# A change to a kernel

A Trainium2 kernel in raw Bass. Each change is traced through the code before it is run; then its result is given, and at the end why.

## The inputs

From the reference program:

~~~python
D_MODEL = 1024
BATCH = 1
SEQ = 512
DEPTH = 1
GRID_W = 64
CTX_LEN = 256
EPS = 1e-6
NA_HEADS = 8
HEAD_DIM = 64
NA_WIDTH = NA_HEADS * HEAD_DIM
NA_ROWS = 8
NA_COLS = 16
ROPE_THETA = 10000.0
SSD_HEADS = 8
SSD_HEAD_DIM = 64
SSD_WIDTH = SSD_HEADS * SSD_HEAD_DIM
SSD_GROUPS = 2
SSD_STATE = 128
SSD_CONV = 3
SSD_CHUNK = 128
GN = SSD_GROUPS * SSD_STATE
XBC_WIDTH = SSD_WIDTH + 2 * GN
MIX_WIDTH = NA_WIDTH + SSD_WIDTH
IN_WIDTH = 3 * NA_WIDTH + SSD_WIDTH + XBC_WIDTH + 2 * SSD_HEADS
D_FF = 2816
FFN_CONV = 3
N_MIXERS = 2
ATT_Q_HEADS = 16
ATT_KV_HEADS = 4
ATT_GROUP = ATT_Q_HEADS // ATT_KV_HEADS
ATT_HEAD_DIM = 64
WINDOW = 128
ATT_BLOCK = 128
REL_BUCKETS = 32
REL_MAX_DIST = 128
RET_HEADS = 4
RET_QK_DIM = D_MODEL // RET_HEADS
RET_V_DIM = 2 * RET_QK_DIM
RET_CHUNK = 128
ROPE_BASE = 10000.0
FFN_HIDDEN = -(-8 * D_MODEL // (3 * 256)) * 256
_drawn_inputs = setup_inputs
def setup_inputs(seed=0):
    out = dict(first_inputs(seed))
    for name, value in second_inputs(seed + 1).items():
        if name != "x":
            out[name + "_2"] = value
    return out
def setup_inputs(seed=0):
    import zlib
    import numpy as np
    out = dict(_drawn_inputs(seed))
    spreads = {}
    factors = {'ctx': 17.372,
     'rpb': 7.085,
     'ssd_conv_b': 8.0,
     'ssd_d': 8.0,
     'ffn_conv_b': 8.0,
     'att_sink_2': 8.0,
     'mix_norm_pre_2': 4.493,
     'mix_norm_post_2': 3.291,
     'ffn_norm_pre_2': 3.019,
     'ffn_norm_post_2': 4.415,
     'c_ctx': 5.075}
    for name, (base, spread) in spreads.items():
        noise = np.random.default_rng([zlib.crc32(name.encode()), seed]).standard_normal(out[name].shape)
        drawn = base * np.exp(spread * noise) if base else spread * noise
        out[name] = __import__('jax').numpy.asarray(drawn.astype(out[name].dtype))
    for name, factor in factors.items():
        out[name] = (out[name] * factor).astype(out[name].dtype)
    return out
~~~

## The kernel

This version passes the check below. Parts that the changes do not touch are left out, as marked.

~~~python
from contextlib import ExitStack
import concourse.bass as bass
import numpy as np
from concourse import mybir
ALU = mybir.AluOpType
ACT = mybir.ActivationFunctionType
F32 = mybir.dt.float32
F32R = mybir.dt.float32r
AX_X = mybir.AxisListType.X
P = 128
D = 1024
DC = D // P
S = 512
CTX = 256
ROWS = 8
EPS = 1e-6
# ... lines 17 to 24 left out
BLK = 2048
# ... lines 26 to 33 left out
VARIANT = [0, 1, 1, 2]
VAR_AT = [16, 8, 0]
WT = 48
PCOL, _at = {}, 0
for _n, _w in [("norm1", 8), ("norm2", 8), ("final", 8), ("mixpre", 8), ("mixpost", 8), ("ffnpre", 8),
               ("ffnpost", 8), ("ssdnorm", 4), ("conv", 32), ("d", 4), ("fconv", 4 * FC), ("adab", 48),
               ("adab2", 48), ("cvec", 16), ("c2", 8), ("sink", 16), ("dtb", 1), ("alog", 1), ("relb", 16)]:
    PCOL[_n] = (_at, _w)
# ... lines 42 to 48 stand in the diff
ARENA = 28672
A_HCTX, A_ACC1, A_VT, A_VCT, A_XSCT, A_BCT = 0, 2048, 6144, 8192, 9216, 10240
A_KT, A_KCT, A_X, A_XST, A_BT, A_CT, A_COS, A_SIN, A_TMP = 10752, 12800, 13824, 17920, 19968, 20992, 22016, 22528, 23040
A_QT, A_ZT, A_CON2 = 13824, 25088, 15872
# ... lines 53 to 59 stand in the diff
        self.eng, self.sem, self.n, self.turn = eng, sem, 0, 0
    def __call__(self, ins):
        self.n += 1
        ins.then_inc(self.sem, 1)
        self.eng.wait_ge(self.sem, self.n + self.turn)
    def loop(self, i, per):
        self.turn, self.per, self.at = i * per, per, self.n
    def end(self, turns):
        assert self.n - self.at == self.per, (self.n - self.at, self.per)
        self.n, self.turn = self.at + self.per * turns, 0
def build(nc, T):
    es = ExitStack()
    with es:
        def sb(name, shape, dt=F32):
            return es.enter_context(nc.sbuf_tensor(name, shape, dt))
        def sem(name):
            return es.enter_context(nc.semaphore(name))
        ps = [es.enter_context(nc.psum_tensor(f"bank{i}", [P, 512], F32)) for i in range(8)]
# ... lines 78 to 83 left out
        arena = sb("arena", [P, ARENA])
# ... lines 85 to 87 left out
        small = sb("small", [P, 1024])
        cdec = sb("chunk_decay", [P, 96])
        ysq_buf = sb("y_squares", [P, S])
        def view(tensor, at, *dims):
            v = tensor[:, at:at + int(np.prod(dims))]
# ... lines 93 to 97 left out
        def view4(tensor, at, a, b, c):
            return tensor[:, at:at + a * b * c].rearrange("p (a b c) -> p a b c", b=b, c=c)
        def A(at, *dims):
            return view(arena, at, *dims)
        def par_(name, rows=P):
            return par[0:rows, PCOL[name][0]:PCOL[name][0] + PCOL[name][1]]
        def con_(name):
            return con[:, CCOL[name][0]:CCOL[name][0] + CCOL[name][1]]
        ident, trif, trib, ones = con_("ident"), con_("trif"), con_("trib"), con_("ones")
        conv = par_("conv").rearrange("p (t n) -> p t n", t=4)
        fconv = par_("fconv").rearrange("p (t n) -> p t n", t=4)
        silu_c, mod1, gain1 = view(small, 0, DC, 2), view(small, 16, 16, 2), view(small, 48, DC, 2)
        modb = view(small, 64, 32)
        gain2 = view(small, 96, DC)
        mod2 = view(small, 104, 48)
        silu_c2, gain3, gain4 = view(small, 152, DC), view(small, 160, DC), view(small, 168, DC)
        post1, post2 = view(small, 176, DC), view(small, 184, DC)
        neg_max, row_sum, row_inv, sink_e = (view(small, 192 + 16 * k, 16) for k in range(4))
        neg_a = small[0:16, 512:513]
        neg_sink, sink_in, ctx_top = view(small, 256, 16), view(small, 272, 16), view(small, 288, 16)
        dtok = view(small, 520, 6, 32)
        cscol = view(small, 712, 2, 48)
        tmp48 = view(small, 808, 2, 48)
        wend = view(small, 904, 2, 48)
        par_in, con_in, x_in, ctx_in, wdt_in, x_again, cs_in, con2_in = map(sem, (
            "par_in", "con_in", "x_in", "ctx_in", "wdt_in", "x_again", "cs_in", "con2_in"))
        raw_in = [sem(f"raw_in{s}") for s in range(2)]
        ada_in = [sem(f"ada_in{s}") for s in range(2)]
        row_in = [sem(f"row_in{s}") for s in range(4)]
        hi_done, lo_done = sem("hi_done"), sem("lo_done")
        half_used = sem("half_used")
        tile_free = sem("tile_free")
        z_done = sem("z_done")
        ctx_done, ctx_free = sem("ctx_done"), sem("ctx_free")
        silu_done, ada_used = sem("silu_done"), sem("ada_used")
        row_done, row_out, modt_done, mod_ready = sem("row_done"), sem("row_out"), sem("modt_done"), sem("mod_ready")
        dve_ch = sem("dve_chain")
        sq_done, sq_used, mean_done = sem("sq_done"), sem("sq_used"), sem("mean_done")
        xn_done, aff_done, h_low, hctx_ready = sem("xn_done"), sem("aff_done"), sem("h_low"), sem("hctx_ready")
        tap_done, tap_silu = sem("tap_done"), sem("tap_silu")
        dt_done, dt_act, dt_dve = sem("dt_done"), sem("dt_act"), sem("dt_dve")
        tr_done, tr_even, tr_odd = sem("tr_done"), sem("tr_even"), sem("tr_odd")
        col_done, modb_ready = sem("col_done"), sem("modb_ready")
        brow_done, brow_sb, brow_out, copies_out = sem("brow_done"), sem("brow_sb"), sem("brow_out"), sem("copies_out")
        bias_in, bias2_in = sem("bias_in"), sem("bias2_in")
        down_done, down_free = sem("down_done"), sem("down_free")
        low_chunks_read = sem("low_chunks_read")
        g_hi, g_split = sem("g_hi"), sem("g_split")
        out_ready, out_done = sem("out_ready"), sem("out_done")
        yn_done, xr_odd, out_odd = sem("yn_done"), sem("xr_odd"), sem("out_odd")
        at1 = {n: sem(f"att1_{n}") for n in ("zero", "scores", "top", "nmax", "probs", "rinv", "norm", "ptr", "pt", "pv", "ohi", "olo")}
        at2 = {n: sem(f"att2_{n}") for n in ("zero", "scores", "nmax", "probs", "sinkin", "sinke", "rinv", "norm",
                                              "ptr", "pt_act", "pt_dve", "pv", "ohi", "olo")}
        sd = {n: sem(f"ssd_{n}") for n in ("tr", "tok", "cs", "col", "wend", "xw", "st", "stf", "cb", "cbf", "bc",
                                           "dmin", "dexp", "e", "bcf", "m", "y", "yf", "yz", "sq", "mean", "root", "yn", "hi", "lo")}
        brow_dram = nc.dram_tensor("bias_rows", (16, 512), F32, kind="Internal").ap()
        copies_dram = nc.dram_tensor("bias_copies", (16, P, 512), F32, kind="Internal").ap()
# ... lines 155 to 161 stand in the diff
                                      A(A_CT, 2, S), A(A_ZT, 4, S))
        vkey, vctx, xtok, btok = A(A_VKEY, 8, 512), A(A_VCTX, 2, 512), A(A_XTOK, 6, 512), A(A_BTOK, 6, 256)
        cosT, sinT, tmp = A(A_COS, S), A(A_SIN, S), A(A_TMP, 4, 512)
        mask = ada[:, 3072:3840].rearrange("p (v r c) -> p v r c", v=3, r=8)
        bias_w = ada[:, 0:3072].rearrange("p (r h c) -> p r h c", h=NA_HEADS, r=8)
        dtrow = [arena[0:16, A_DTROW + 768 * k:A_DTROW + 768 * (k + 1)] for k in range(4)]
        onehot, negrow, brow = (arena[0:32, A_CON2:A_CON2 + 512], arena[0:16, A_CON2 + 512:A_CON2 + 1024],
                                arena[0:16, A_CON2 + 1024:A_CON2 + 1536])
        def load_ada(eng, src, c, off=0):
            eng.wait_ge(ada_used, c - 1 + off)
            s = c % 2
            eng.dma_start(ada[:, s * BLK:(s + 1) * BLK], src).then_inc(ada_in[s], 16)
        def load_block(sp, b, off=0, wait_pe=False):
            if b >= 2 or not isinstance(off, int):
                sp.wait_ge(lo_done, (b - 1) + off)
                if wait_pe:
                    sp.wait_ge(half_used, 2 * (b - 1))
            src = T["w"][bass.ds(b + off, 1)].rearrange("a p n -> p (a n)")
            sp.dma_start(w_raw[b % 2][:], src).then_inc(raw_in[b % 2], 16)
        def high(act, b, off=0):
            act.wait_ge(raw_in[b % 2], 16 * (b // 2 + 1) + off * 8)
            if b >= 2:
                act.wait_ge(half_used, 2 * (b - 1) + 2 * off)
            nc.scalar.activation(w_hi[b % 2][:], w_raw[b % 2][:], ACT.Copy).then_inc(hi_done, 1)
        def low(pool, b, off=0):
            pool.wait_ge(hi_done, b + 1 + off)
            if b >= 2:
                pool.wait_ge(half_used, 2 * (b - 1) + 2 * off)
            for q in range(4):
                part = slice(q * 512, q * 512 + 512)
                last = nc.gpsimd.tensor_tensor(w_lo[b % 2][:, part], w_raw[b % 2][:, part], w_hi[b % 2][:, part], ALU.subtract)
            last.then_inc(lo_done, 1)
        def chunk_products(b, ft, bank, k):
            hi, lo = (w[b % 2][:, :].rearrange("p (f k n) -> p f k n", f=2, k=DC) for w in (w_hi, w_lo))
            for m, (w, x) in enumerate(((hi, h_hi), (hi, h_lo), (lo, h_hi))):
                last = nc.tensor.matmul(bank[:, :], w[:, ft, k, :], x[:, k, :], start=k == 0 and m == 0, stop=k == DC - 1 and m == 2)
            return last
        def products(pe, b, ft, bank, off=0):
            if ft == 0:
                pe.wait_ge(lo_done, b + 1 + off)
            for k in range(DC):
                last = chunk_products(b, ft, bank, k)
# ... lines 204 to 222 left out
        def down_products(pe, b, off, gslot, first, last_block):
            pe.wait_ge(lo_done, b + 1 + off)
            hi, lo = (w[b % 2][:, :].rearrange("p (k f n) -> p k f n", k=2, f=DC) for w in (w_hi, w_lo))
            def product(k, f):
                for m, (w, x) in enumerate(((hi, h_hi), (hi, h_lo), (lo, h_hi))):
                    last = nc.tensor.matmul(ps[f][:, :], w[:, k, f, :], x[:, 2 * gslot + k, :], start=first and k == 0 and m == 0,
# ... lines 229 to 234 left out
                        b.then_inc(down_done, 1)
                    else:
                        a.then_inc(half_used, 1)
                        b.then_inc(half_used, 1)
            else:
                for k in range(2):
# ... lines 241 to 250 stand in the diff
                act.wait_ge(sq_used, k - 1)
            nc.scalar.activation(buf[:, k % 2, 0:n], src, ACT.Square).then_inc(sq_done, 1)
        def add_squares(dve, r, c, buf, n=S):
            k = 8 * r + c
            dve.wait_ge(sq_done, k + 1)
            if k:
                dve.wait_ge(sq_used, k)
# ... lines 258 to 260 left out
            if c == 0:
                nc.vector.tensor_copy(s, buf[:, k % 2, 0:n]).then_inc(sq_used, 1)
            else:
                nc.vector.tensor_tensor(s, s, buf[:, k % 2, 0:n], ALU.add).then_inc(sq_used, 1)
        def mean(pe, r, buf, bank, n=S):
            pe.wait_ge(sq_used, 8 * r + 8)
            s = buf[:, 2, 0:n] if r != 1 else tmp[:, 3, 0:n]
            for t in range(n // P):
                last = nc.tensor.matmul(ps[bank][:, t:t + 1], s[:, t * P:(t + 1) * P], con_("mean")[:, 0:1], start=True, stop=True)
            last.then_inc(mean_done, 1)
        def root(act, r, bank, n=S):
            act.wait_ge(mean_done, r + 1)
            nc.scalar.activation(rcol[r], ps[bank][:, 0:n // P], ACT.Sqrt, bias=con_("eps")).then_inc(root_done, 1)
        def scale_of(dve, r):
# ... lines 275 to 281 stand in the diff
            return last
        def affine(act, m, gain, shift, xn, hb):
            for c in range(DC):
                k = 8 * m + c
                act.wait_ge(xn_done, k + 1)
                src = xn[:, c % 2, :] if m else X[:, c, :]
                nc.scalar.activation(h_hi[:, c, :], src, ACT.Identity, bias=shift(c), scale=gain(c))
                if k >= 2:
                    act.wait_ge(h_low, k - 1)
                nc.scalar.activation(hb[:, c % 2, :], src, ACT.Identity, bias=shift(c),
                                     scale=gain(c)).then_inc(aff_done, 1)
        def normalise(dve, m, src, xn, hb, bank):
            for c in range(DC + 1):
                if c < DC:
# ... lines 296 to 298 left out
                    nc.vector.tensor_tensor(xn[:, c % 2, :], src[:, c, :], ps[bank][:, :], ALU.mult).then_inc(xn_done, 1)
# ... lines 300 to 303 left out
        SQ1, SQ2, SQF = A(A_TMP, 3, 512), A(A_SQ, 3, 512), view(ada, 0, 3, 512)
        HB1 = A(A_BT, 2, 512)
        XN2, HB2 = A(A_T, 2, 512), A(A_T + 1024, 2, 512)
        wdt_hi, wdt_lo = sb("w_dt_hi", [P, DC * 16], F32R), sb("w_dt_lo", [P, DC * 16], F32R)
        wdt_ready, hctx_scaled, xr_done, v2_done, v2_free, mod2_ready, wdt_h, vwin_ready = map(sem, (
            "wdt_ready", "hctx_scaled", "xr_done", "v2_done", "v2_free", "mod2_ready", "wdt_h", "vwin_ready"))
# ... lines 310 to 313 left out
        vwin = A(A_VWIN, 2, 4, 128)
# ... lines 315 to 322 left out
        for c in range(0, 6, 2):
            src = [(bT, k * 128) if k < 4 else (bcT, (k - 4) * 128) for k in (c, c + 1)]
            TR.append(([v[:, f, at:at + 128] for v, at in src for f in range(2)],
# ... lines 326 to 328 left out
        prob1, pt1 = [A(at, 512) for at in A_PROB], [A(at, 4, 256) for at in A_PT]
        def attention1_pe(pe):
# ... lines 331 to 338 left out
            def turn(G, odd):
# ... lines 340 to 343 left out
                for kb in range(4):
                    part = slice(kb * 128, (kb + 1) * 128)
# ... lines 346 to 367 left out
        def out1(G, odd):
            j, t = G // 4, G % 4
            rows, at = slice(64 * odd, 64 * odd + 64), 128 * odd
# ... lines 371 to 403 left out
        def attention1_dve(dve):
            s = at1
            def top(G, odd):
                j, t, u = G // 4, G % 4, 2 * G + odd
                local = ps[u % 3][:, 0:256].rearrange("p (r c) -> p r c", r=ROWS)
                at, col = VAR_AT[VARIANT[t]], slice(u % 16, u % 16 + 1)
                dve.wait_ge(s["scores"], u + 1)
                nc.vector.tensor_tensor(local, local, mask[:, VARIANT[t]], ALU.add).then_inc(s["top"], 1)
# ... lines 412 to 416 left out
            def inverse(G):
                two = slice(2 * G % 16, 2 * G % 16 + 2)
                dve.wait_ge(s["probs"], 2 * G + 2)
                nc.vector.reciprocal(row_inv[:, two], row_sum[:, two]).then_inc(s["rinv"], 1)
# ... lines 421 to 449 left out
        def attention2_pe(pe):
# ... lines 451 to 458 left out
            def turn(G, hq):
# ... lines 460 to 463 left out
                for kb in range(hi - lo):
                    part = slice(kb * 128, (kb + 1) * 128)
# ... lines 466 to 537 left out
        def attention2_dve(dve, link):
# ... lines 539 to 541 left out
            def top(G, hq):
                g, t, lo, hi = span2(G)
                u, w, off = 4 * G + hq, 128 * (hi - lo), (1 - (t - lo)) * 128
# ... lines 545 to 554 left out
            def inverse(G):
# ... lines 556 to 558 left out
                nc.vector.reciprocal(row_inv[:, four], row_sum[:, four]).then_inc(s["rinv"], 1)
# ... lines 560 to 641 left out
        def ssd_pe(pe):
# ... lines 643 to 682 left out
            def y_mean(c):
                pe.wait_ge(sd["sq"], c + 1)
                for f in range(4):
                    last = nc.tensor.matmul(ps[7][:, c:c + 1], y_sq[:, f, :], con_("mean512")[:, 0:1], start=f == 0, stop=f == 3)
                last.then_inc(sd["mean"], 1)
# ... lines 688 to 702 left out
        def ssd_act(act):
# ... lines 704 to 721 left out
            act.wait_ge(sd["mean"], 4)
            nc.scalar.activation(y_root, ps[7][:, 0:4], ACT.Sqrt, bias=con_("eps")).then_inc(sd["root"], 1)
# ... lines 724 to 726 left out
        def y_squares(act, c):
            act.wait_ge(sd["yz"], c + 1)
            if c:
                act.wait_ge(sd["mean"], c)
            nc.scalar.activation(y_sq, chunk_of(xsT, c), ACT.Square).then_inc(sd["sq"], 1)
        def ssd_dve(dve, link):
            for n in range(10):
# ... lines 734 to 741 left out
                if k:
                    nc.vector.tensor_tensor(new, new, ps[6 + d][:, :], ALU.add).then_inc(sd["stf"], 1)
# ... lines 744 to 771 left out
            def y_out(c):
                dve.wait_ge(sd["y"], c + 1)
                for f in range(4):
                    dst = xsT[:, f, c * 128:(c + 1) * 128]
# ... lines 776 to 791 left out
            nc.vector.reciprocal(y_root, y_root).then_inc(sd["root"], 1)
# ... lines 793 to 802 left out
        def _(sp):
# ... lines 804 to 850 left out
            sp.wait_ge(mod2_ready, 1)
            src = bass.AP(tensor=copies_dram.tensor, offset=P - 1, ap=[[511, P], [512 * P, QH], [1, 384]])
            sp.wait_ge(copies_out, 16)
            sp.dma_start(A(A2_BIAS, QH, 384), src).then_inc(bias2_in, 16)
# ... lines 855 to 868 left out
        def _(pool):
# ... lines 870 to 877 left out
            nc.gpsimd.memset(A(A_QT, 4096), 0.0).then_inc(at1["zero"], 1)
# ... lines 879 to 882 left out
            for f in range(DC):
                pool.wait_ge(sqf_done, f + 1)
                if f == 0:
                    nc.gpsimd.tensor_copy(SQF[:, 2, :], SQF[:, 0, :]).then_inc(sqf_used, 1)
                else:
                    pool.wait_ge(sqf_used, f)
                    nc.gpsimd.tensor_tensor(SQF[:, 2, :], SQF[:, 2, :], SQF[:, f % 2, :], ALU.add).then_inc(sqf_used, 1)
            nc.gpsimd.memset(A(A2_K, 4096), 0.0).then_inc(at2["zero"], 1)
# ... lines 891 to 894 left out
            def odd_sums(base, done):
                for f in range(1, DC, 2):
                    pool.wait_ge(yn_done, base + f + 1)
                    nc.gpsimd.tensor_tensor(XR[:, f, :], XR[:, f, :], YN[:, f, :], ALU.add).then_inc(done, 1)
# ... lines 899 to 903 left out
        def _(pe):
# ... lines 905 to 913 left out
            spread(pe, 0, 4).then_inc(scale_out, 1)
# ... lines 915 to 920 left out
            spread(pe, 1, 5, CTX).then_inc(scale_out, 1)
            def ctx_product(n, off=0):
                raw = w_raw[(n // 2) % 2][:, :].rearrange("p (f k n) -> p f k n", f=2, k=DC)
                if n >= 2:
                    pe.wait_ge(ctx_free, n - 1 + off)
# ... lines 926 to 930 left out
            def w_in_tile(n, off=0, ctx=True):
                pe.wait_ge(tile_free, n - 3 + off)
                if ctx:
                    if n % 2 == 0:
                        pe.wait_ge(lo_done, n // 2 + 1 + off // 2)
# ... lines 936 to 939 left out
            nc.tensor.matmul(ps[7][0:16, :], par_("relb", 32), onehot, start=True, stop=True).then_inc(brow_done, 1)
# ... lines 941 to 961 left out
            last.then_inc(col_done, 1)
# ... lines 963 to 965 left out
            for k, (srcs, _) in enumerate(TR):
                if k == TR_DT:
# ... lines 968 to 976 left out
                    nc.tensor.matmul(ps[6][:, 96:192], ones, dtok[:, :, 16:32], start=True, stop=True).then_inc(sd["cs"], 1)
# ... lines 978 to 981 left out
                for m, src in enumerate(srcs):
                    last = nc.tensor.transpose(ps[k % 4][:, m * 128:(m + 1) * 128], src, ident)
# ... lines 984 to 991 left out
            def tiles(b0, f0, turns):
                with pe.Fori(0, turns) as i:
                    for n in range(4):
                        pe.wait_ge(tile_free, f0 + n - 3 + 4 * i)
# ... lines 996 to 1014 left out
            def rest(b0, f0, turns):
                tiles(b0 + 2, f0 + 4, turns - 1)
            def down(b0, g0):
# ... lines 1018 to 1020 left out
                with pe.Fori(0, 4) as i:
# ... lines 1022 to 1037 left out
                last.then_inc(half_used, 1)
            rest(B_OUT, F_OUT, 2)
            mean(pe, 2, SQ2, 4)
            spread(pe, 2, 4).then_inc(scale_out, 1)
            pe.wait_ge(tile_free, F_UP)
            lead(pe, B_UP, 8)
            tiles(B_UP + 2, F_UP + 4, 9)
# ... lines 1045 to 1062 stand in the diff
            rest(B_QKV, F_QKV, 3)
            pe.wait_ge(tile_free, F_QKV + 4)
            for t in range(4):
                for f in range(2):
                    at = (t % 2) * 256 + f * 128
                    last = nc.tensor.transpose(ps[4 + t // 2][:, at:at + 128], vt2[:, f, t * 128:(t + 1) * 128], ident)
# ... lines 1069 to 1074 stand in the diff
            mean(pe, 4, SQ2, 4)
            spread(pe, 4, 4).then_inc(scale_out, 1)
            for f in range(DC):
                pe.wait_ge(sq_done, 40 + f + 1)
                for t in range(4):
                    last = nc.tensor.matmul(ps[5][:, t:t + 1], SQ2[:, f % 2, t * P:(t + 1) * P], con_("mean")[:, 0:1],
                                            start=f == 0 and t == 0, stop=f == DC - 1 and t == 3)
                    if t == 2 and f == DC - 1:
                        last.then_inc(sq_used, 1)
                last.then_inc(sq_used if f < DC - 1 else mean_done, 1)
            spread(pe, 5, 5).then_inc(scale_out, 1)
# ... lines 1086 to 1091 left out
            mean(pe, 6, SQ2, 4)
            spread(pe, 6, 4).then_inc(scale_out, 1)
        @block.scalar
        def _(act):
            act.wait_ge(par_in, 16)
            nc.scalar.activation(silu_c, par_("cvec").rearrange("p (a b) -> p a b", b=2), ACT.Silu).then_inc(silu_done, 1)
            nc.scalar.activation(silu_c2, par_("c2"), ACT.Silu).then_inc(silu_done, 1)
# ... lines 1099 to 1105 left out
            for j in range(4):
                last = nc.scalar.activation(A(A_ACC1, 2048)[0:2, j * 512:(j + 1) * 512], ps[j][0:2, :], ACT.Copy)
# ... lines 1108 to 1118 left out
            for c in range(DC):
                nc.scalar.activation(HC[:, c, :], HC[:, c, :], ACT.Identity, bias=mod1[:, c, 1:2],
                                     scale=gain1[:, c, 1:2]).then_inc(hctx_ready, 1)
            taps = 0
            for n, (kind, j) in enumerate(KINDS):
                if 5 <= n < 19:
                    load_ada(act, T["ada1"][n + 5], n + 5)
                if kind in ("xs", "b", "c"):
# ... lines 1127 to 1130 left out
                    for dst, src, buf, made, summed in todo:
# ... lines 1132 to 1135 left out
                        nc.scalar.activation(buf, src, ACT.Identity, bias=conv[:, 3, m:m + 1],
                                             scale=conv[:, 1, m:m + 1]).then_inc(tap_done, 1)
                        act.wait_ge(summed, n + 1)
                        nc.scalar.activation(dst[:, j, :], buf, ACT.Silu).then_inc(tap_silu, 1)
                if kind == "z" and j == 0:
# ... lines 1141 to 1143 left out
                    nc.scalar.activation(dtrow[0][:, S:], ps[7][0:16, 0:CTX], ACT.Identity, bias=par_("dtb", 16)).then_inc(dt_act, 1)
                    nc.scalar.activation(neg_a, par_("alog", 16), ACT.Exp).then_inc(dt_act, 1)
# ... lines 1146 to 1164 left out
            def gate(b0, f0, conv_taps, u, i=0):
                act.wait_ge(tile_free, f0 + 2 * u - 2 + 4 * i)
                act.wait_ge(half_used, 2 * b0 + 2 * u + 1 + 4 * i)
                buf, bank = HB2[:, u % 2, :], ps[2 * (u % 2)]
                if conv_taps:
                    j = 2 * i + u
                    nc.scalar.activation(buf, bank[:, :], ACT.Identity, bias=fconv[:, 3, bass.ds(j, 1)],
                                         scale=fconv[:, 1, bass.ds(j, 1)]).then_inc(tap_done, 1)
                    act.wait_ge(tile_free, f0 + 2 * u + 1 + 4 * i)
                    nc.scalar.activation(buf, buf, ACT.Silu).then_inc(tap_silu, 1)
                else:
                    nc.scalar.activation(buf, bank[:, :], ACT.Silu).then_inc(tap_silu, 1)
                high(act, b0 + u + 2, 2 * i)
            def glu(b0, f0, conv_taps, n):
                with act.Fori(0, 10) as i:
                    gate(b0, f0, conv_taps, 0, i)
                    gate(b0, f0, conv_taps, 1, i)
                gate(b0, f0, conv_taps, 20)
# ... lines 1183 to 1185 left out
                gate(b0, f0, conv_taps, 21)
            def hidden_high(b0, t, off=0):
                act.wait_ge(half_used, 2 * b0 + (2 * (t - 1) if t >= 2 else 0) + 2 * off)
                src = HID[:, bass.ds(2 * t + 2 * off, 2), :]
                nc.scalar.activation(h_hi[:, 2 * (t % 2):2 * (t % 2) + 2, :], src, ACT.Copy).then_inc(g_hi, 1)
            def down_act(b0, f_end):
                act.wait_ge(tile_free, f_end)
                high(act, b0 + 2)
                with act.Fori(0, 4) as i:
# ... lines 1195 to 1198 left out
            for n in range(8):
                act.wait_ge(tile_free, F_OUT + n + 1)
                squares(act, 2, n, XR[:, n, :], SQ2)
# ... lines 1202 to 1207 left out
            high(act, 49)
            high(act, 50)
            for f in range(DC):
                act.wait_ge(down_free, f + 1)
                squares(act, 3, f, XR[:, f, :], SQ2)
                if f == 0:
                    act.wait_ge(ada_used, 48)
# ... lines 1215 to 1223 stand in the diff
                high(act, b + 2)
            attention2_act(act)
            for n in range(8):
                act.wait_ge(tile_free, F_O + n + 1)
                squares(act, 4, n, YN[:, n, :], SQ2)
                if n % 2:
                    high(act, B_O + n // 2 + 2)
            root(act, 4, 4)
            for f in range(DC):
# ... lines 1233 to 1236 left out
                squares(act, 5, f, XR[:, f, :], SQ2)
            root(act, 5, 5)
            affine(act, 3, lambda c: gain4[:, c:c + 1], lambda c: mod2[:, 24 + c:25 + c], XN2, HB2)
            glu(B_UP2, F_UP2, False, 2)
            down_act(B_DOWN2, F_UP2 + 44)
            for f in range(DC):
                act.wait_ge(down_free, 8 + f + 1)
                squares(act, 6, f, YN[:, f, :], SQ2)
            root(act, 6, 4)
        @block.vector
        def _(dve):
            link = Chain(dve, dve_ch)
            def add_ada1(c):
                k, s = c % 8, c % 2
                dst = acc1[:, (c // 8 - 1) * BLK:(c // 8) * BLK]
                dve.wait_ge(ada_in[s], 16 * (c // 2 - 3))
                dve.wait_ge(ada_used, c)
                src, by = ada[:, s * BLK:(s + 1) * BLK], silu_c[:, k, 0:1]
                if k == 0:
                    nc.vector.tensor_scalar(dst, src, by, None, ALU.mult).then_inc(ada_used, 1)
                else:
                    nc.vector.scalar_tensor_tensor(out=dst, in0=src, scalar=by, in1=dst, op0=ALU.mult, op1=ALU.add).then_inc(ada_used, 1)
# ... lines 1259 to 1265 stand in the diff
                        link(nc.vector.tensor_scalar(dst, src, silu_c2[:, 0:1], None, ALU.mult))
                        continue
                    ins = nc.vector.scalar_tensor_tensor(out=dst, in0=src, scalar=silu_c2[:, k:k + 1], in1=dst,
                                                         op0=ALU.mult, op1=ALU.add)
                    if k < 7:
                        link(ins)
                    else:
                        ins.then_inc(ada_used, 1)
            def outer_taps(buf, src, w, m, n, done):
                link(nc.vector.scalar_tensor_tensor(out=buf[:, 1:n], in0=src[:, 0:n - 1], scalar=w[:, 0, m], in1=buf[:, 1:n],
                                                    op0=ALU.mult, op1=ALU.add))
                nc.vector.scalar_tensor_tensor(out=buf[:, 0:n - 1], in0=src[:, 1:n], scalar=w[:, 2, m], in1=buf[:, 0:n - 1],
                                               op0=ALU.mult, op1=ALU.add).then_inc(done, 1)
# ... lines 1279 to 1281 left out
            dve.wait_ge(scale_out, 1)
# ... lines 1283 to 1285 left out
            link(nc.vector.tensor_tensor(mod1, ps[6][:, 0:32].rearrange("p (a b) -> p a b", b=2),
                                         par_("adab")[:, 0:16].unsqueeze(2).to_broadcast([P, 16, 2]), ALU.add))
            nc.vector.scalar_tensor_tensor(out=gain1, in0=mod1[:, 8:16, :], scalar=1.0,
                                           in1=par_("norm1").unsqueeze(2).to_broadcast([P, 8, 2]), op0=ALU.add,
# ... lines 1290 to 1293 left out
            dve.wait_ge(scale_out, 2)
# ... lines 1295 to 1302 left out
            def rope(src, dst, scale):
                nc.vector.scalar_tensor_tensor(out=tmp[:, 0, :], in0=src[:, :], scalar=scale, in1=cosT, op0=ALU.mult, op1=ALU.mult)
                for q in range(4):
                    to, of = slice(32 * q, 32 * q + 32), slice(32 * (q ^ 1), 32 * (q ^ 1) + 32)
                    last = nc.vector.scalar_tensor_tensor(out=tmp[to, 1, :], in0=src[of, :], scalar=scale, in1=sinT[to],
                                                          op0=ALU.mult, op1=ALU.mult)
                link(last)
                if scale == 1.0:
                    nc.vector.tensor_tensor(dst, tmp[:, 0, :], tmp[:, 1, :], ALU.add).then_inc(tile_free, 1)
                    return
                for odd in range(2):
                    rows = slice(64 * odd, 64 * odd + 64)
                    one, two = (tmp[rows, k, :].rearrange("p (r t c) -> p r t c", r=ROWS, t=4) for k in range(2))
                    last = nc.vector.tensor_tensor(dst[rows, odd, :].rearrange("p (t r c) -> p r t c", t=4, r=ROWS), one, two, ALU.add)
                last.then_inc(tile_free, 1)
            taps = 0
            for n, (kind, j) in enumerate(KINDS):
                if kind == "z":
                    break
                bank, cbank = ps[n % 4], ps[4 + n % 2][:, 0:CTX]
# ... lines 1323 to 1337 left out
                elif kind == "v":
                    nc.vector.tensor_copy(vT[:, j, :], bank[:, :]).then_inc(tile_free, 1)
# ... lines 1340 to 1348 left out
                if n == 3:
                    dve.wait_ge(brow_done, 1)
                    nc.vector.tensor_tensor(brow, ps[7][0:16, :], negrow, ALU.add).then_inc(brow_sb, 1)
# ... lines 1352 to 1358 left out
            nc.vector.tensor_scalar(r[2], r[1], 1.0, None, ALU.add).then_inc(dt_dve, 1)
# ... lines 1360 to 1366 left out
            link(nc.vector.tensor_tensor(r[3], r[3], r[1], ALU.add))
            nc.vector.scalar_tensor_tensor(out=r[0], in0=r[0], scalar=0.0, in1=r[3], op0=ALU.max, op1=ALU.add).then_inc(dt_dve, 1)
            dve.wait_ge(dt_dve, 4)
            nc.vector.tensor_scalar(r[1], r[0], neg_a, None, ALU.mult).then_inc(dt_dve, 1)
            dve.wait_ge(col_done, 1)
            link(nc.vector.tensor_tensor(modb, ps[4][:, 0:32], par_("adab")[:, 16:48], ALU.add))
            nc.vector.scalar_tensor_tensor(out=gain2, in0=modb[:, 16:24], scalar=1.0, in1=par_("norm2"), op0=ALU.add,
# ... lines 1374 to 1382 left out
            for k in range(1, N_TR, 2):
                if k == TR_DT:
# ... lines 1385 to 1387 left out
                    link(nc.vector.tensor_copy(cscol, ps[6][:, 0:96].rearrange("p (d m) -> p d m", d=2)))
# ... lines 1389 to 1406 left out
            ssd_dve(dve, link)
            dve.wait_ge(x_again, 16)
            for n in range(8):
                dve.wait_ge(half_used, 2 * B_OUT + n + 1)
                nc.vector.scalar_tensor_tensor(out=XR[:, n, :], in0=ps[n % 4][:, :], scalar=modb[:, n:n + 1], in1=XR[:, n, :],
                                               op0=ALU.mult, op1=ALU.add).then_inc(tile_free, 1)
                add_squares(dve, 2, n, SQ2)
            scale_of(dve, 2)
            dve.wait_ge(scale_out, 3)
            normalise(dve, 1, XR, XN2, HB2, 4)
            def hidden_low(g0, t, off=0):
                dve.wait_ge(g_hi, g0 + t + 1 + off)
                part = slice(2 * (t % 2), 2 * (t % 2) + 2)
                nc.vector.tensor_tensor(h_lo[:, part, :], HID[:, bass.ds(2 * t + 2 * off, 2), :], h_hi[:, part, :],
                                        ALU.subtract).then_inc(g_split, 1)
            def gated(u, i=0):
                j, buf, bank = 2 * i + u, HB2[:, u % 2, :], 2 * (u % 2)
                dve.wait_ge(tap_done, 14 + u + 1 + 2 * i)
                outer_taps(buf, ps[bank], fconv, bass.ds(j, 1), S, tile_free)
                add_ada2(u, 2 * i)
                dve.wait_ge(tap_silu, 14 + u + 1 + 2 * i)
# ... lines 1428 to 1438 stand in the diff
            gated(21)
            def down_dve(g0, with_ada):
                if with_ada:
                    add_ada2(22)
                    add_ada2(23)
                with dve.Fori(0, 4) as i:
                    hidden_low(g0, 2, 2 * i)
                    hidden_low(g0, 3, 2 * i)
                hidden_low(g0, 10)
            down_dve(0, True)
            for f in range(DC):
                dve.wait_ge(*((down_done, f + 1) if f < DC - 1 else (half_used, 2 * B_QKV)))
                nc.vector.scalar_tensor_tensor(out=XR[:, f, :], in0=ps[f][:, :], scalar=modb[:, 24 + f:25 + f], in1=XR[:, f, :],
                                               op0=ALU.mult, op1=ALU.add).then_inc(down_free, 1)
                if f:
# ... lines 1454 to 1474 stand in the diff
                nc.vector.scalar_tensor_tensor(out=XR[:, f, :], in0=XR[:, f, :], scalar=par_("final")[:, f:f + 1], in1=ps[6][:, :],
                                               op0=ALU.mult, op1=ALU.mult).then_inc(xr_done, 1)
            for n in range(12):
                dve.wait_ge(half_used, 2 * B_QKV + n + 1)
                bank = ps[n % 4]
                if n < 2:
                    dve.wait_ge(at2["zero"], 1)
                    for k in range(4):
                        to, of = slice(64 * (k % 2), 64 * (k % 2) + 64), slice(64 * (k // 2), 64 * (k // 2) + 64)
                        last = nc.vector.tensor_copy(k2[to, 2 * n + k // 2, k % 2, :], bank[of, :])
                elif n < 4:
                    last = nc.vector.tensor_copy(vt2[:, n - 2, :], bank[:, :])
                else:
                    last = nc.vector.tensor_scalar(q2[:, n - 4, :], bank[:, :], 0.125, None, ALU.mult)
                last.then_inc(tile_free, 1)
            dve.wait_ge(v2_done, 1)
            for t in range(4):
# ... lines 1492 to 1497 stand in the diff
                nc.vector.tensor_copy(YN[:, n, :], ps[n % 4][:, :]).then_inc(tile_free, 1)
                add_squares(dve, 4, n, SQ2)
            def add_normed(r, bank, post, done):
                for f in range(DC):
                    nc.vector.scalar_tensor_tensor(out=YN[:, f, :], in0=YN[:, f, :], scalar=post[:, f:f + 1], in1=ps[bank][:, :],
                                                   op0=ALU.mult, op1=ALU.mult).then_inc(yn_done, 1)
                    if f % 2 == 0:
                        dve.wait_ge(yn_done, 8 * (r // 5) + f + 1)
                        nc.vector.tensor_tensor(XR[:, f, :], XR[:, f, :], YN[:, f, :], ALU.add).then_inc(done, 1)
            scale_of(dve, 4)
            dve.wait_ge(scale_out, 6)
            add_normed(4, 4, post1, xr_done)
            scale_of(dve, 5)
            dve.wait_ge(scale_out, 7)
            normalise(dve, 3, XR, XN2, HB2, 5)
            def gated2(u, i=0):
                dve.wait_ge(tap_silu, 36 + u + 1 + 2 * i)
                dve.wait_ge(half_used, 2 * B_UP2 + 2 * u + 2 + 4 * i)
                nc.vector.tensor_tensor(HID[:, bass.ds(2 * i + u, 1), :].rearrange("p a n -> p (a n)"), HB2[:, u % 2, :],
                                        ps[2 * (u % 2) + 1][:, :], ALU.mult).then_inc(tile_free, 2)
            with dve.Fori(0, 10) as i:
# ... lines 1519 to 1525 left out
            for f in range(DC):
                dve.wait_ge(*((down_done, 7 + f + 1) if f < DC - 1 else (half_used, 2 * B_END)))
                nc.vector.tensor_copy(YN[:, f, :], ps[f][:, :]).then_inc(down_free, 1)
                if f:
                    add_squares(dve, 6, f - 1, SQ2)
            add_squares(dve, 6, 7, SQ2)
            scale_of(dve, 6)
            dve.wait_ge(scale_out, 8)
            add_normed(6, 4, post2, out_ready)
def t5_bucket(rel):
    nb = BUCKETS // 2
    exact = nb // 2
    n = np.abs(rel)
    nf = np.maximum(n, 1).astype(np.float32)
    ratio = np.log(nf / np.float32(exact)) / np.float32(np.log(MAX_DIST / exact))
    large = np.minimum(exact + (ratio * np.float32(nb - exact)).astype(np.int32), nb - 1)
    return np.where(rel > 0, nb, 0) + np.where(n < exact, n, large)
def constants():
    i = np.arange(P)
    f32 = np.float32
# ... lines 1546 to 1552 stand in the diff
        start = np.clip(qc - NA_COLS // 2, 0, 64 - NA_COLS)
        kc = KEY_COL[t] + np.arange(32)
        inside = (kc[None] >= start[:, None]) & (kc[None] < start[:, None] + NA_COLS)
        mask[:, VARIANT[t]] = np.where(np.tile(inside, (8, 1)), 0.0, NEG).astype(f32)[:, None, :]
    tok = np.arange(S)
    freqs = f32(10000.0) ** (-np.arange(16, dtype=f32) / f32(16))
    ang = np.concatenate([(tok // 64).astype(f32)[:, None] * freqs, (tok % 64).astype(f32)[:, None] * freqs], axis=1)
    cos, sin = np.cos(ang).T.astype(f32), np.sin(ang).T.astype(f32)
    cs = np.concatenate([np.tile(cos, (4, 1)), np.concatenate([-sin, sin, -sin, sin])], axis=1)
    rel = np.arange(512) - 255
    inside = np.abs(rel) <= WINDOW
    con2 = np.zeros((32, 1024), f32)
    con2[:, :512] = (t5_bucket(rel)[None] == np.arange(BUCKETS)[:, None]) & inside[None]
    con2[:, 512:] = np.where(inside, 0.0, NEG)[None]
    return con, mask.reshape(P, 768), cs, con2
def kernel(**inputs):
    from concourse import bacc
    from concourse.bass_utils import run_bass_kernel_spmd
    a = {k: np.asarray(v) for k, v in inputs.items()}
    def cols(v):
        return v.reshape(-1, P).T
    def tiles(w, order=None):
        t = w.reshape(DC, P, -1, P)
        if order is not None:
# ... lines 1577 to 1579 left out
    def down(w):
        return w.reshape(FC // 2, 2, P, D).transpose(0, 2, 1, 3).reshape(FC // 2, P, BLK)
# ... lines 1582 to 1584 left out
    w = np.concatenate([
# ... lines 1586 to 1591 left out
    f32 = np.float32
    conv = np.concatenate([a["ssd_conv_w"][0], a["ssd_conv_b"]])
    fconv = np.concatenate([a["ffn_conv_w"][0], a["ffn_conv_b"]])
    p = {
        "norm1": cols(a["norm1_w"][0]), "norm2": cols(a["norm2_w"][0]), "final": cols(a["final_norm_w"]),
        "mixpre": cols(a["mix_norm_pre_2"][0]), "mixpost": cols(a["mix_norm_post_2"][0]),
        "ffnpre": cols(a["ffn_norm_pre_2"][0]), "ffnpost": cols(a["ffn_norm_post_2"][0]),
        "ssdnorm": cols(a["ssd_norm_w"][0]),
        "conv": conv.reshape(4, 8, P).transpose(2, 0, 1).reshape(P, 32),
        "d": np.broadcast_to(a["ssd_d"][0].reshape(4, 2, 1), (4, 2, 64)).reshape(4, P).T,
        "fconv": fconv.reshape(4, FC, P).transpose(2, 0, 1).reshape(P, 4 * FC),
        "adab": cols(a["ada_b"][0]), "adab2": cols(a["ada_b_2"][0]),
        "cvec": np.stack([cols(a["c"][0]), cols(a["c_ctx"])], axis=2).reshape(P, 16), "c2": cols(a["c_2"][0]),
        "sink": np.broadcast_to(a["att_sink_2"][0][None], (P, QH)),
        "dtb": a["dt_bias"][0].reshape(16, 1), "alog": a["a_log"][0].reshape(16, 1), "relb": a["rel_bias_2"],
    }
    par = np.zeros((P, NPAR), f32)
    for name, v in p.items():
        at, n = PCOL[name]
        par[:v.shape[0], at:at + n] = v
    rows = np.zeros((16, 15, NA_HEADS, WT), f32)
# ... lines 1613 to 1629 left out
~~~

## The check

Each version is built for the chip and then run in the instruction-level simulator with its race detector on. The run must end, and the outputs must be finite and agree with the reference within bounds. A version can fail by a data race, a semaphore race, a deadlock, NaN or inf, wrong values, a read of memory that it has not written, or a refusal by the build. The simulator fills memory that was never written with NaN and refuses most reads of bytes that still belong to an earlier tile. The race detector takes semaphore waits and drains, with what follows from them, as order. Queue order serves between TensorE's matmuls and transposes, except in the row-tile case below; on another engine it does not order a compute instruction's write after an earlier compute instruction's read, whatever the distance. It also counts as data races, when nothing orders them, two engines on one PSUM bank and 32-partition quadrant, reads included; two matmuls from different row tiles of one tiling mode into one bank and quadrant; and two Pool instructions in which different Q7 cores both read or both write the same 16 partitions, the cores being counted from each operand's start partition. A wait on an engine's compute instruction covers its earlier compute instructions. Most reads of SBUF or PSUM bytes last written under another tensor's name are refused, padding included.

## Change 1, to the kernel above

~~~diff
--- before.py
+++ after.py
@@ -42,7 +42,7 @@
     _at += _w
 NPAR = _at
 CCOL, _at = {}, 0
-for _n, _w in [("ident", 128), ("trif", 128), ("trib", 128), ("ones", 128), ("mean", 128), ("mean512", 128), ("eps", 1)]:
+for _n, _w in [("ident", 128), ("trif", 128), ("trib", 128), ("ones", 128), ("mean", 128), ("mean512", 128), ("eps", 1), ("epseps", 1), ("epsmean", 1)]:
     CCOL[_n] = (_at, _w)
     _at += _w
 NCON = _at
@@ -53,7 +53,7 @@
 A_VCTX, A_VKEY, A_DTROW, A_XTOK, A_BTOK = 0, 2048, 22016, 6144, 22016
 A_VWIN, A_PROB, A_PT = 1024, [9216, 9728, 10240, 1024], [23552, 27136]
 A_HIN, A_XW, A_STATE, A_XDT, A_CS, A_CB, A_E = 2048, 0, 1024, 0, 10240, 14336, 22016
-A_XR, A_HID, A_ACC2, A_T, A_SQ = 0, 4096, 15360, 21504, 23552
+A_XR, A_HID, A_ACC2, A_ACC2B, A_T, A_SQ = 0, 4096, 18432, 25088, 21504, 23552
 A2_Q, A2_K, A2_BIAS, A2_PROB, A2_PT, A2_Y = 4096, 8192, 12288, 18432, 21504, 4096
 class Chain:
     def __init__(self, eng, sem):
@@ -155,7 +155,7 @@
         block = es.enter_context(nc.Block())
         row_slot = [ada[:, 0:BLK], ada[:, BLK:], A(A_ACC1, BLK), A(A_ACC1 + BLK, BLK)]
         X, XR, HC = A(A_X, DC, S), A(A_XR, DC, S), A(A_HCTX, DC, CTX)
-        acc1, acc2 = A(A_ACC1, 4096), A(A_ACC2, 6144)
+        acc1, acc2 = A(A_ACC1, 4096), [A(A_ACC2, 3072), A(A_ACC2B, 3072)]
         HID, YN = A(A_HID, FC, S), A(A2_Y, DC, S)
         q1, kT, kcT, vT, vcT = view4(arena, A_QT, 4, 2, S), A(A_KT, 4, S), A(A_KCT, 4, CTX), A(A_VT, 4, S), A(A_VCT, 4, CTX)
         xsT, xscT, bT, bcT, cT, zT = (A(A_XST, 4, S), A(A_XSCT, 4, CTX), A(A_BT, 2, S), A(A_BCT, 2, CTX),
@@ -241,10 +241,11 @@
                     for f in range(DC):
                         last = product(k, f)
                     last.then_inc(half_used, 1)
-        root_done, sink_ready, scale_done, scale_out, sqf_done, sqf_used, fold = map(sem, (
-            "root_done", "sink_ready", "scale_done", "scale_out", "sqf_done", "sqf_used", "fold"))
+        root_done, both_mean, scale_done, scale_out, sqf_done, sqf_used, both_root = map(sem, (
+            "root_done", "both_mean", "scale_done", "scale_out", "sqf_done", "sqf_used", "both_root"))
+        both_done = sem("both_done")
         rcol = {r: small[:, 1000:1004] for r in range(7)}
-        rcol[1], fcol, f_root, both_scale = small[:, 1016:1018], small[:, 1004:1008], small[:, 1008:1012], small[:, 1012:1016]
+        rcol[1], f_root, both_scale = small[:, 1016:1018], small[:, 1008:1012], small[:, 1012:1016]
         def squares(act, r, c, src, buf, n=S):
             k = 8 * r + c
             if k >= 2:
@@ -275,7 +276,8 @@
             dve.wait_ge(root_done, r + 1)
             nc.vector.reciprocal(rcol[r], rcol[r]).then_inc(scale_done, 1)
         def spread(pe, r, bank, n=S, of=None):
-            pe.wait_ge(scale_done, r + 1)
+            if r is not None:
+                pe.wait_ge(scale_done, r + 1)
             col = rcol[r] if of is None else of
             for t in range(n // P):
                 last = nc.tensor.matmul(ps[bank][:, t * P:(t + 1) * P], col[:, t:t + 1].to_broadcast([P, P]), ident, start=True, stop=True)
@@ -1045,18 +1047,27 @@
             last_turn(B_UP + 20, F_UP + 40)
             pe.wait_ge(tile_free, F_QKV)
             down(B_DOWN, 0)
+            def column_sums(bank, f0, f1):
+                for f in range(f0, f1):
+                    at = f % 24 * 128
+                    last = nc.tensor.matmul(ps[bank][:, f:f + 1], acc2[f // 24][:, at:at + 128], ones[:, 0:1], start=True, stop=True)
+                return last
             pe.wait_ge(down_free, 1)
             pe.wait_ge(ada_used, 48)
-            for f in range(48):
-                last = nc.tensor.matmul(ps[0][:, f:f + 1], acc2[:, f * 128:(f + 1) * 128], ones[:, 0:1], start=True, stop=True)
-            last.then_inc(col_done, 1)
+            column_sums(0, 0, 8)
             pe.wait_ge(down_free, 8)
             pe.wait_ge(sqf_used, 8)
+            pe.wait_ge(sq_used, 32)
             for t in range(4):
-                nc.tensor.matmul(ps[4][:, 4 + t:5 + t], SQF[:, 2, t * P:(t + 1) * P], con_("mean")[:, 0:1], start=True, stop=True)
+                part = slice(t * P, (t + 1) * P)
+                nc.tensor.matmul(ps[4][:, 4 + t:5 + t], SQF[:, 2, part], con_("mean")[:, 0:1], start=True, stop=False)
+                last = nc.tensor.matmul(ps[4][:, 4 + t:5 + t], SQ2[:, 2, part], con_("epsmean"), start=False, stop=True)
+            last.then_inc(both_mean, 1)
+            column_sums(0, 8, 16).then_inc(col_done, 1)
+            pe.wait_ge(both_done, 1)
+            spread(pe, None, 5, of=both_scale).then_inc(scale_out, 1)
             mean(pe, 3, SQ2, 4)
-            pe.wait_ge(fold, 4)
-            spread(pe, 3, 5, of=both_scale).then_inc(scale_out, 1)
+            column_sums(7, 16, 24)
             spread(pe, 3, 6).then_inc(scale_out, 1)
             pe.wait_ge(mod2_ready, 1)
             lead(pe, B_QKV, 16)
@@ -1069,6 +1080,8 @@
             last.then_inc(v2_done, 1)
             pe.wait_ge(v2_free, 4)
             pe.wait_ge(tile_free, F_O)
+            column_sums(7, 24, 48).then_inc(col_done, 1)
+            pe.wait_ge(mod2_ready, 2)
             attention2_pe(pe)
             pe.wait_ge(at2["olo"], 2 * NG)
             tiles(B_O, F_O, 2)
@@ -1215,9 +1228,9 @@
                 if f >= 2:
                     act.wait_ge(sqf_used, f - 1)
                 nc.scalar.activation(SQF[:, f % 2, :], XR[:, f, :], ACT.Square, scale=par_("final")[:, f:f + 1]).then_inc(sqf_done, 1)
+            act.wait_ge(both_mean, 1)
+            nc.scalar.activation(f_root, ps[4][:, 4:8], ACT.Sqrt, bias=con_("epseps")).then_inc(both_root, 1)
             root(act, 3, 4)
-            act.wait_ge(fold, 2)
-            nc.scalar.activation(f_root, fcol, ACT.Sqrt, bias=con_("eps")).then_inc(fold, 1)
             act.wait_ge(mod2_ready, 1)
             affine(act, 2, lambda c: gain3[:, c:c + 1], lambda c: mod2[:, c:c + 1], XN2, HB2)
             for b in range(B_QKV, B_O):
@@ -1259,7 +1272,7 @@
             def add_ada2(j, off=0):
                 s = j % 2
                 dve.wait_ge(ada_in[s], 16 * ((24 + j) // 2 - 3) + 8 * off)
-                dst = acc2[:, bass.ds(256 * j + 256 * off, 256)]
+                dst = acc2[j // 12][:, bass.ds(256 * (j % 12) + 256 * off, 256)]
                 for k in range(8):
                     src = ada[:, s * BLK + k * 256:s * BLK + (k + 1) * 256]
                     if k == 0:
@@ -1428,11 +1441,12 @@
                 dve.wait_ge(half_used, 2 * B_UP + 2 * u + 2 + 4 * i)
                 nc.vector.tensor_tensor(HID[:, bass.ds(j, 1), :].rearrange("p a n -> p (a n)"), buf, ps[bank + 1][:, :],
                                         ALU.mult).then_inc(tile_free, 1)
-            with dve.Fori(0, 10) as i:
-                link.loop(i, 2 * 8)
-                gated(0, i)
-                gated(1, i)
-                link.end(10)
+            for first, turns in ((0, 6), (12, 4)):
+                with dve.Fori(0, turns) as i:
+                    link.loop(i, 2 * 8)
+                    gated(first, i)
+                    gated(first + 1, i)
+                    link.end(turns)
             gated(20)
             hidden_low(0, 0)
             hidden_low(0, 1)
@@ -1454,21 +1468,13 @@
                     add_squares(dve, 3, f - 1, SQ2)
             add_squares(dve, 3, 7, SQ2)
             dve.wait_ge(col_done, 2)
-            link(nc.vector.tensor_tensor(mod2, ps[0][:, 0:48], par_("adab2"), ALU.add))
+            link(nc.vector.tensor_tensor(mod2[:, 0:16], ps[0][:, 0:16], par_("adab2")[:, 0:16], ALU.add))
             link(nc.vector.scalar_tensor_tensor(out=gain3, in0=mod2[:, 8:16], scalar=1.0, in1=par_("mixpre"), op0=ALU.add, op1=ALU.mult))
-            nc.vector.tensor_tensor(gain3, gain3, par_("final"), ALU.mult)
-            nc.vector.scalar_tensor_tensor(out=gain4, in0=mod2[:, 32:40], scalar=1.0, in1=par_("ffnpre"), op0=ALU.add, op1=ALU.mult)
-            nc.vector.tensor_tensor(post1, mod2[:, 16:24], par_("mixpost"), ALU.mult)
-            nc.vector.tensor_tensor(post2, mod2[:, 40:48], par_("ffnpost"), ALU.mult).then_inc(mod2_ready, 1)
+            nc.vector.tensor_tensor(gain3, gain3, par_("final"), ALU.mult).then_inc(mod2_ready, 1)
+            dve.wait_ge(both_root, 1)
+            nc.vector.reciprocal(both_scale, f_root).then_inc(both_done, 1)
+            dve.wait_ge(scale_out, 4)
             scale_of(dve, 3)
-            dve.wait_ge(scale_done, 4)
-            nc.vector.tensor_tensor(fcol, rcol[3], rcol[3], ALU.mult).then_inc(fold, 1)
-            dve.wait_ge(fold, 1)
-            nc.vector.tensor_tensor(fcol, fcol, ps[4][:, 4:8], ALU.mult).then_inc(fold, 1)
-            dve.wait_ge(fold, 3)
-            link(nc.vector.reciprocal(both_scale, f_root))
-            nc.vector.tensor_tensor(both_scale, both_scale, rcol[3], ALU.mult).then_inc(fold, 1)
-            dve.wait_ge(scale_out, 4)
             normalise(dve, 2, XR, XN2, HB2, 5)
             dve.wait_ge(scale_out, 5)
             for f in range(DC):
@@ -1492,6 +1498,11 @@
                 src = ps[4 + t // 2][:, 256 * (t % 2):256 * (t % 2) + 256].rearrange("p (g n) -> p g n", g=4)
                 nc.vector.tensor_copy(vtok2[:, t].rearrange("p g (b n) -> p g b n", b=2),
                                       src.unsqueeze(2).to_broadcast([P, 4, 2, 64])).then_inc(v2_free, 1)
+            dve.wait_ge(col_done, 3)
+            link(nc.vector.tensor_tensor(mod2[:, 16:48], ps[7][:, 16:48], par_("adab2")[:, 16:48], ALU.add))
+            nc.vector.scalar_tensor_tensor(out=gain4, in0=mod2[:, 32:40], scalar=1.0, in1=par_("ffnpre"), op0=ALU.add, op1=ALU.mult)
+            nc.vector.tensor_tensor(post1, mod2[:, 16:24], par_("mixpost"), ALU.mult)
+            nc.vector.tensor_tensor(post2, mod2[:, 40:48], par_("ffnpost"), ALU.mult).then_inc(mod2_ready, 1)
             attention2_dve(dve, link)
             for n in range(8):
                 dve.wait_ge(half_used, 2 * B_O + n + 1)
@@ -1546,7 +1557,7 @@
     trif = (i[:, None] <= i[None, :]).astype(f32)
     con = np.concatenate([np.eye(P, dtype=f32), trif, np.ascontiguousarray(trif.T), np.ones((P, P), f32),
                           np.full((P, P), 1.0 / D, f32), np.full((P, P), 1.0 / 512, f32),
-                          np.full((P, 1), EPS, f32)], axis=1)
+                          np.full((P, 1), EPS, f32), np.full((P, 1), EPS * EPS, f32), np.full((P, 1), EPS / D, f32)], axis=1)
     mask = np.zeros((P, 3, 8, 32), f32)
     for t in range(4):
         qc = 16 * t + np.arange(16)
~~~

### Trace

**Step 1. The hunks.**
- Constants: `con` gains columns `epseps` and `epsmean` (769 to 771 columns).
- Arena: `acc2` was one block, 15360..21504. It becomes two of 3072: 18432..21504 and 25088..28160.
- Semaphores: `sink_ready` and `fold` go; `both_mean`, `both_root`, `both_done` come; `fcol` goes.
- `spread` skips its wait when `r is None`.
- PE: `column_sums` is split over bank 0 (f 0..15) and bank 7 (f 16..47). A two-matmul sum goes to `ps[4][:, 4:8]`. `col_done` reaches 3.
- ACT: `f_root` comes from PSUM before `root(act, 3, 4)`.
- DVE: `add_ada2` picks a half; the Fori of 10 becomes 6 and 4; `mod2` is made in two parts; `mod2_ready` reaches 2.
- Host: `EPS * EPS` and `EPS / D` are appended.

**Step 2. The algebra.** With q = mean(x²) and m = mean(x²w²), final norm then the mixer norm scales by r / sqrt(r²m + eps), r² = 1/(q + eps). That equals 1 / sqrt(m + eps·q + eps²). The matmuls add m (SQF by 1/D) and eps·q (SQ2 sum by EPS/D); the bias is EPS². `reciprocal(both_scale, f_root)` gives the full factor, and gain3 still carries `final`. The values agree. The host's concatenation order matches CCOL.

**Step 3. The accumulating pair.** Does `start=True` on column 4+t spoil another group? Each pair is adjacent: start, then `start=False` on the same column. The Trainium skill's PSUM page says the flag clears bits over the bank and leaves data, so finished columns survive. No group is open across another start. Operands are SBUF fp32 with a [P, 1] moving side, which is legal. SQ2's sum is complete by `pe.wait_ge(sq_used, 32)`, since r = 3 raises 25..32.

**Step 4. Loops.** Links per `gated`: one in `outer_taps`, seven in `add_ada2`, so 16 for two, matching `link.loop(i, 2 * 8)`.
- First loop, i=0: j=0, 1, destination 0 and 256 of half 0. i=5: off=10, j=10, 11, ending at 3072.
- Second loop, i=0: `gated(12)`, ada wait 16·(18−3)=240. The old i=6 gave 144+96=240. Half 1, offset 0. i=3: j=18, 19, offset 1536 and 1792.
- Then 20..23 reach 2048..3072 of half 1.
The tap_done wait for first=12, i=0 is 14+13=27, as in the old turn 6. `link.end(6)` adds 96 and `link.end(4)` adds 64, 160 in all as before. In `column_sums`, f=23 reads half 0 at 2944 and f=24 half 1 at 0; chunk j feeds f=2j, 2j+1, so the split is right.

**Step 5. Who else owns the acc2 bytes?** HID spans 4096..15360, XN2 and HB2 21504..23552, SQ2 23552..25088; neither half overlaps. Bytes from 18432 were xsT, bT and cT, whose users precede the end of the output product, and DVE reaches `gated` only after waiting on `half_used` and `scale_out` of that stage. Bytes from 25088 were zT and the second `A_PT`, also earlier.

After the write, the bias DMA goes to 12288..18432 after `mod2_ready` 1. Could it hit half 0, whose f 16..23 may still be unread? It ends at 18432, where the half begins, so no. `A2_PROB` starts at 18432 but is filled from scores that PE issues after all sums. `A2_PT` likewise follows PE work behind `pe.wait_ge(mod2_ready, 2)`. The places of `vt2` and `vtok2` are in lines left out; half 1 must survive their writes, and this cannot be checked.

**Step 6. Bank 4, two engines.** ACT reads `ps[4][:, 4:8]`; may PE write columns 0..3 by `mean(pe, 3, ...)` at once? PE first does `pe.wait_ge(both_done, 1)`, DVE raises that after `both_root`, and ACT raises that by the read itself. Between them PE writes bank 0 only. Next, `root` reads after mean_done 4 while PE uses banks 7 and 6. Bank 4 stays apart.

**Step 7. Banks 0 and 7.** f 0..7 go to bank 0 after `down_free` 1, which is DVE's read of it; DVE meanwhile reads banks 1..7. DVE reads columns 0..15 after col_done 2, raised by the last of f 8..15. PE returns to bank 0 in `lead` after mod2_ready 1.

Bank 7 was released by `down_free` 8. Columns 16..23 must live through the QKV stage. DVE takes the QKV tiles from `ps[n % 4]`, the V transposes use banks 4 and 5, and spreads 5 and 6. The body of `lead` is left out. The later sums clear bits, not those columns. DVE reads 16..47 after col_done 3, with PE held at mod2_ready 2, so no collision follows.

**Step 8. Circular waits.** The chain is: ACT squares and Pool sums, PE both_mean, ACT both_root, DVE both_done, PE scale_out 4 and mean, ACT root, DVE `scale_of`, PE scale_out 5. DVE needs col_done 2 before both_root, and PE raises it before waiting on both_done. DVE waits for scale_out 4 before `scale_of(dve, 3)`, and PE needs no scale_done for that spread. Later, PE gives v2_done, DVE four v2_free, PE col_done 3, DVE mod2_ready 2. Each link precedes its need, so nothing cycles.

**Step 9. Removed waits and DVE hazards.** The fold waits guarded `fcol`, `f_root` and `both_scale`; `fcol` is gone, and the other two are now behind `both_root` and `both_done`. mod2 and gain3's first form are linked before being read. both_scale is read only by PE after both_done. The later mod2 write is linked before gain4, post1 and post2; the final increment covers them. ACT's affine 2 reads mod2 columns 0..7 only, disjoint from 16..47. ACT's affine 3 comes after PE work behind mod2_ready 2. The final XR rewrite follows normalise; its `h_lo` waits are partly unprinted but unchanged.

**Step 10. Counts and space.** scale_out goes 4, 5, then 6 at `spread(pe, 4, 4)`, as expected. Waits for mod2_ready 1 and col_done 2 have one incrementing engine each, in order. Semaphores grow by one, to about 130 of the 256 on the core, of which some are reserved. `con` grows by 8 bytes; a full sum cannot be formed because some allocations are unprinted. Whether an unprinted line uses `sink_ready` is likewise unseen; the sink has its own `sinkin` and `sinke`.

**Step 11. Weighing.** No printed line breaks. The riskiest new access is the late read of half 1 and of bank 7 columns 16..23 across the QKV stage. Bank reuse is closed by `bank = ps[n % 4]` and `pe.wait_ge(mod2_ready, 2)`; what remains is the unprinted place of `vt2` and `vtok2`. The forecast is a pass.

Verdict before the run: it passes the check (chance of passing: 84 in 100).

### Result

The version passed the check.

## Why change 1 passed

A near version failed with a data race:

~~~text
RaceCondition: Single-core race (core 0)
READ(arena) without proper synchronization with prior op WRITE(arena) that updates bias2_in to 16, but this READ only waited on bias2_in >= 0. The prior op is SDMA packets on HWDGE queue of SP (qSPDynamicHW) engines 0,1,2,3,4,5,6,7,8,9,10,11,12,13,14,15 (#104 on engine 0).
Prior Instruction I-213 :  SP DMACopy wait:S[copies_out]>=16 out=[dt.float32@arena_set+12288:[[28672, 128], [384, 16], [1, 384]]] in=[dt.float32@bias_copies_set+127:[[511, 128], [65536, 16], [1, 384]]] queue=qSPDynamicHW mode=Copy oob_is_err=True cce_op=AluOpType.bypass single_packet=False ant_dge_precooked=True  update:S[bias2_in]+=16
[cut]
~~~

From that version to this one:

~~~diff
--- before.py
+++ after.py
@@ -54,6 +54,5 @@
 A_VWIN, A_PROB, A_PT = 1024, [9216, 9728, 10240, 1024], [23552, 27136]
 A_HIN, A_XW, A_STATE, A_XDT, A_CS, A_CB, A_E = 2048, 0, 1024, 0, 10240, 14336, 22016
-A_XR, A_HID, A_ACC2, A_T, A_SQ = 0, 4096, 15360, 21504, 23552
-A_ACC2B = 25088
+A_XR, A_HID, A_ACC2, A_ACC2B, A_T, A_SQ = 0, 4096, 18432, 25088, 21504, 23552
 A2_Q, A2_K, A2_BIAS, A2_PROB, A2_PT, A2_Y = 4096, 8192, 12288, 18432, 21504, 4096
 class Chain:
~~~

The easiest place to break is the late read of half 0 of `acc2`. SP starts the bias DMA after `sp.wait_ge(mod2_ready, 1)` and `copies_out`. DVE raises `mod2_ready` to 1 after `dve.wait_ge(col_done, 2)`, and PE raises that at `column_sums(0, 8, 16)`. Only later does PE issue `column_sums(7, 16, 24)`, so nothing orders the DMA against it.

`A(A2_BIAS, QH, 384)` covers 12288 + 16·384 = 12288..18432. In the near version `A_ACC2` is 15360, so half 0 is 15360..18432 and f 16..23 read 17408..18432, inside the DMA's destination. The message names I-213 writing arena+12288 and a READ that waited only on `bias2_in >= 0`. It does not print the reader; likely it is the matmuls of `column_sums(7, 16, 24)`.

`A_ACC2` = 18432 starts the half where the DMA ends. Half 1 at 25088 is clear of it in both versions. In the kernel before the change the same DMA overlapped `acc2`, but all 48 sums were issued before `col_done` reached 2, hence before `mod2_ready`. The rule, from the message and the check, is that a wait or a drain, or what follows from them, must order a DMA write against an engine's access to the same bytes.

The trace in hindsight. The forecast was right. Step 5 decided it: it asked whether the bias DMA could hit the unread f 16..23, and closed that with the end at 18432, exactly what the near run shows. Recounted: 16·384 = 6144; 16 links per two `gated` calls; both ada waits give 240; f 23 reads at offset 2944. The open doubts over `vt2` and `vtok2`, the body of `lead` and any use of `sink_ready` rested on left-out lines. The pass shows no fault there in the simulator, which settles nothing about the chip.

To carry over. When part of a buffer's reads moves behind the semaphore that releases a DMA into a neighbouring or overlapping range, compare the DMA's whole destination span with the bytes still unread.
